# A change to a kernel

A Trainium2 kernel in raw Bass. Each change is traced through the code before it is run; then its result is given, and at the end why.

## The inputs

From the reference program:

~~~python
D_MODEL = 1024
BATCH = 1
SEQ = 256
DEPTH = 2
DEC_BATCH = 8
DEC_SEQ = 8
PAST_LEN = 256
PAGE_SIZE = 128
N_EVEN = (DEPTH + 1) // 2
N_ODD = DEPTH // 2
A_HEADS = 8
A_KV_HEADS = 2
A_HEAD_DIM = D_MODEL // 16
A_WIDTH = A_HEADS * A_HEAD_DIM
ROT_DIM = A_HEAD_DIM // 4
ROPE_THETA = 500000.0
IDX_HEADS = 4
IDX_DIM = A_HEAD_DIM
TOPK_MAX = 256
Q_BLOCK = 128
RET_HEADS = 4
RET_HEAD_DIM = D_MODEL // 8
RET_WIDTH = RET_HEADS * RET_HEAD_DIM
RET_THETA = 10000.0
RET_CHUNK = 128
D_RNN = D_MODEL
RG_BLOCKS = 8
RG_BLOCK_W = D_RNN // RG_BLOCKS
CONV_W = 4
RG_C = 8.0
D_FF = 128 * ((8 * D_MODEL // 3 + 127) // 128)
EPS = 1e-6
N_MOD = 9
EVEN_SIZES = (A_WIDTH, A_KV_HEADS * A_HEAD_DIM, A_KV_HEADS * A_HEAD_DIM, IDX_HEADS * IDX_DIM, IDX_HEADS, IDX_DIM,
              RET_WIDTH, RET_WIDTH, RET_WIDTH, RET_WIDTH)
P_EVEN = sum(EVEN_SIZES)
kernel_name = 'hybrid_dsa_retention_rglru_step'
~~~

The reference program's inputs, by name, type and shape:

~~~text
x_prompt: float32 [1, 256, 1024]
x_sample: float32 [8, 8, 1024]
cache_k: float32 [1, 20, 128, 2, 64]
cache_v: float32 [1, 20, 128, 2, 64]
cache_kidx: float32 [1, 20, 128, 64]
state_ret: float32 [1, 8, 4, 128, 128]
state_conv: float32 [1, 8, 3, 1024]
state_rglru: float32 [1, 8, 1024]
page_table: int32 [8, 2]
c_prompt: float32 [1, 1024]
c_sample: float32 [8, 1024]
w_ada: float32 [2, 1024, 9216]
b_ada: float32 [2, 9216]
g_pre: float32 [2, 3, 1024]
g_post: float32 [2, 3, 1024]
w_ffn_gate: float32 [2, 2, 1024, 2816]
w_ffn_up: float32 [2, 2, 1024, 2816]
w_ffn_down: float32 [2, 2, 2816, 1024]
w_in_even: float32 [1, 1024, 3140]
w_out_even: float32 [1, 1024, 1024]
w_in_odd: float32 [1, 1024, 2048]
w_out_odd: float32 [1, 1024, 1024]
conv_w: float32 [1, 4, 1024]
conv_b: float32 [1, 1024]
w_rg_a: float32 [1, 8, 128, 128]
b_rg_a: float32 [1, 1024]
w_rg_x: float32 [1, 8, 128, 128]
b_rg_x: float32 [1, 1024]
rg_lambda: float32 [1, 1024]
~~~

## The kernel

This version passes the check below. Parts that the changes do not touch are left out, as marked.

~~~python
from contextlib import ExitStack
import numpy as np
import concourse.bass as bass
from concourse import mybir
P = 128
F32 = mybir.dt.float32
F32R = mybir.dt.float32r
I32 = mybir.dt.int32
ALU = mybir.AluOpType
ACT = mybir.ActivationFunctionType
AX = mybir.AxisListType.X
D = 1024
KC = D // P
PTOK = 256
NB, NT = 8, 8
STOK = NB * NT
TOK = PTOK + STOK
NCOND = 1 + NB
# ... lines 19 to 22 left out
NMOD = 9
ADA_COLS = 256
A_SLOTS = 6
A_UNITS = 2 * NMOD
CH_L = NMOD * KC
EPS = 1e-6
# ... lines 29 to 32 left out
NH, NKV = 8, 2
NR = NH // NKV
# ... lines 35 to 55 left out
W_BASE = {}
_n = 0
for _stage, _count in (("gate0", FC), ("down0", 2 * KC), ("even_in", EVEN_IN_TILES),
                       ("even_out", OUT_TILES), ("gate1", FC), ("down1", 2 * KC),
                       ("gate2", FC), ("down2", 2 * KC), ("odd_in", ODD_IN_TILES),
                       ("odd_out", OUT_TILES), ("gate3", FC), ("down3", 2 * KC)):
# ... lines 62 to 68 stand in the diff
    return [(stage, "root", EXTRA), (stage, "spread", KC - EXTRA + others)]
ADA_PLAN += into("even_in")
# ... lines 71 to 85 left out
assert _n == KC * A_UNITS, _n
def pieces_of(stage):
# ... lines 88 to 97 stand in the diff
EXTRA_AT = {p: (stage, q) for stage in EXTRA_STAGES for q, p in enumerate(ADA_PIECES[stage, "root"])}
A_RANK = {p: r for r, p in enumerate(p for p in range(KC * A_UNITS)
# ... lines 100 to 102 left out
CR = 2
TN = 107
TC = (0, TN, TOK - TN)
NTC = len(TC)
# ... lines 107 to 109 left out
        self.eng, self.sem, self.n = eng, sem, 0
    def did(self, ins):
        ins.then_inc(self.sem, 1)
        self.n += 1
        return self.n
    def wait(self, at=None):
        self.eng.wait_ge(self.sem, self.n if at is None else at)
# ... lines 117 to 124 left out
def row(ap3, i):
    if isinstance(i, int):
        return ap3[i]
    return ap3[bass.ds(i, 1), :, :].rearrange("o p n -> p (o n)")
def build(nc, t):
    with ExitStack() as ctx:
        sems = {}
        def sem(name):
            if name not in sems:
                sems[name] = ctx.enter_context(nc.semaphore(name))
            return sems[name]
        def sb(name, shape, dt=F32):
            return ctx.enter_context(nc.sbuf_tensor(name, shape, dt))
# ... lines 138 to 154 left out
        xn_hi = sb("xn_hi", [P, KC, TOK], F32R)
        xn_lo = sb("xn_lo", [P, KC, TOK], F32R)
# ... lines 157 to 174 left out
        a_raw = sb("a_raw", [P, A_SLOTS, 4 * ADA_COLS])
        modT = sb("modT", [P, 2 * CH_L, NCOND])
        ada_row = sb("ada_row", [P, A_ROWS, ADA_COLS])
        c32 = sb("c32", [P, KC, 32])
        b_ada = sb("b_ada", [P, 2 * CH_L])
        g_pre = sb("g_pre", [P, 6, KC])
        g_post = sb("g_post", [P, 6, KC])
        rms3 = sb("rms3", [TN, NTC])
        ry3 = sb("ry3", [TN, NTC])
        rx3 = sb("rx3", [TN, NTC])
        s3 = sb("s3", [TN, NTC])
        mean_x = sb("mean_x", [TN, NTC])
        eps = sb("eps", [P, 1])
        warm = sb("warm", [P, 1])
        sqacc = sb("sqacc", [P, TOK])
# ... lines 190 to 196 stand in the diff
        cT = sb("cT", [P, KC, NCOND])
        lam = sb("lam", [P, KC])
        sp = [sb(f"sp{i}", [P, KC]) for i in range(5)]
        ps = ctx.enter_context(nc.psum_tensor("ps", [P, 8, 512], F32))
        B_ADA, B_MOD, B_STAT = (4, 7), 5, 6
        def phase():
            stack = ExitStack()
            return stack, lambda name, shape, dt=F32: stack.enter_context(nc.sbuf_tensor(name, shape, dt))
# ... lines 205 to 209 left out
        stack, pb = phase()
# ... lines 211 to 216 left out
        stack, pb = phase()
        sums_out = moment_buffers("o", pb)
        ex_out = pb("ex_out", [P, EXTRA, 4 * ADA_COLS])
# ... lines 220 to 225 stand in the diff
        perm = pb("perm", [P, P])
# ... lines 227 to 251 left out
        stack, pb = phase()
# ... lines 253 to 274 left out
        w_landed = [[sem(f"w_landed{s}{h}") for h in range(2)] for s in range(2)]
# ... lines 276 to 282 stand in the diff
        a_used = sem("a_used")
        row_ready = sem("row_ready")
        c_zero = sem("c_zero")
        sel_done = sem("sel_done")
        mod_ready = sem("mod_ready")
        coef_ready = sem("coef_ready")
        sil_ready = sem("sil_ready")
        gu_free = sem("gu_free")
        mid_high = sem("mid_high")
# ... lines 292 to 295 left out
        y_evac = sem("y_evac")
# ... lines 297 to 304 left out
        xr_ready = sem("xr_ready")
        xmod_ready, scaled_s = sem("xmod_ready"), sem("scaled_s")
# ... lines 307 to 317 stand in the diff
        SUB = {"down0": 0, "even_out": 1, "down1": 2, "down2": 3, "odd_out": 4, "down3": 5}
        PREP = {"gate0": 0, "even_in": 1, "even_out": 2, "gate1": 3, "gate2": 4, "odd_in": 5,
                "odd_out": 6, "gate3": 7}
        PNORM = {"gate0": 0, "even_in": 1, "gate1": 2, "gate2": 3, "odd_in": 4, "gate3": 5}
        def scale_at(sub, k):
            return CH_L * (sub // 3) + (3 * (sub % 3) + 1) * KC + k
        def shift_at(sub, k):
            return CH_L * (sub // 3) + (3 * (sub % 3)) * KC + k
# ... lines 326 to 345 left out
        B_YSUM, B_MOMENTS, B_RY, B_RX = 2, 3, 6, 5
        ODD_OUT_BANKS = (0, 1, 2, 3, 0, 1, 2, 0)
        def x_stat(prep):
            return 2 * PNORM[prep] + 1
        def y_stat(stage):
            return 2 * SUB[stage] + 2
        def per_sample(ap2):
            return ap2.unsqueeze(2).to_broadcast([P, NB, NT])
        def tokens(ap2):
            return ap2.rearrange("p (b t) -> p b t", b=NB)
        p_evac = sem("p_evac")
        rope_mm, crossed = sem("rope_mm"), sem("crossed")
        rope_done = sem("rope_done")
        perm_in, rope_in = sem("perm_in"), sem("rope_in")
        even_in_dma, even_const = sem("even_in_dma"), sem("even_const")
        PB = 4
# ... lines 362 to 388 left out
        N_PU = 2 * NR
# ... lines 390 to 395 left out
        def logit_banks(u):
# ... lines 397 to 399 left out
            first = 4 if u == N_PU else 0
            return ps[:, first:first + 2, 0:nk]
# ... lines 402 to 407 stand in the diff
            gp.wait_ge(w_high, 2 * n + h + 1)
            gp.tensor_tensor(w_lo[n % 2][:, cols], w_raw[:, n % 2, cols], w_hi[n % 2][:, cols].bitcast(F32),
                             ALU.subtract).then_inc(w_split, 1)
        def boundary(gp, stage, loaded=0):
# ... lines 412 to 416 left out
        def extra_load(gp, stage):
            if stage == "gate1":
                gp.wait_ge(xn_ready, 8 * (PREP["even_out"] + 1))
                gp.wait_ge(kvo_stored, 16 * 3)
# ... lines 421 to 427 stand in the diff
                   "gate3": W_BASE["odd_in"] + ODD_IN_TILES}
        def samples(gp, stage, k):
            sub = PNORM[stage]
            fs = tokens(f[:, k, PTOK:TOK])
            gp.wait_ge(xr_ready, 8 * sub + k + 1)
            gp.tensor_tensor(fs, fs, per_sample(modT[:, scale_at(sub, k), 1:NCOND]), ALU.mult).then_inc(scaled_s, 1)
            gp.wait_ge(scaled_s, (KC - 2) * (sub - 1) + k - 1)
            gp.tensor_tensor(fs, fs, per_sample(modT[:, shift_at(sub, k), 1:NCOND]), ALU.add).then_inc(xmod_ready, 1)
        def ada_load(gp, pieces):
# ... lines 437 to 443 stand in the diff
            for b in range(NB):
                for pg in range(2):
                    page = gp.value_load(pages[0:1, 2 * b + pg:2 * b + pg + 1], min_val=0, max_val=N_PHYS - 1)
                    gp.dma_start(cached[:, b, :, PAGE * pg:PAGE * (pg + 1)],
                                 row(t["pages_kv"], page).rearrange("p (x n) -> p x n", x=3)).then_inc(even_in_dma, 16)
            gp.wait_ge(p_evac, PB + EVEN_BLOCKS)
            gp.wait_ge(rope_done, CR + 16)
# ... lines 451 to 708 left out
        def act_even(act, steps, split_w, n_half, ada_copy):
# ... lines 710 to 748 left out
            def spread(h):
                act.wait_ge(tr_k, h + 1)
                if h:
                    act.wait_ge(kvs_done, h)
                act.activation(kt[:, 0:2, :], ps[:, 0, 0:2 * P].rearrange("p (c n) -> p c n", c=2), ACT.Copy,
                               scale=kdec[:, 0, h:h + 1])
                act.activation(kt[:, 2, :], ps[:, 0, 2 * P:3 * P], ACT.Copy,
                               scale=kdec[:, 1, h:h + 1]).then_inc(kt_ready, 1)
# ... lines 757 to 763 left out
            def turned(u):
# ... lines 765 to 770 left out
                if len(chunks) == 3:
                    last = act.activation(pT[0:STOK, u % 2, 4 * P:6 * P], ps[0:STOK, 2, 0:2 * P], ACT.Copy)
                last.then_inc(pt_ready, 1)
# ... lines 774 to 780 stand in the diff
                act.wait_ge(kv_done, h + 1)
                if h:
                    act.wait_ge(s2_ready, h)
                act.activation(s1[:, :], ps[:, 2, 0:P], ACT.Copy).then_inc(s1_ready, 1)
# ... lines 785 to 805 left out
            for i, k in enumerate(EVEN_OUT_ORDER):
                if i % 4 == 0:
                    act.wait_ge(o_ready, i // 4 + 1)
                act.activation(xn_hi[:, k, :], f[:, k, :], ACT.Copy).then_inc(xn_high, 1)
        def rectify(act, x_):
            act.wait_ge(ix_done, x_ + 1)
            if x_ >= 2:
                act.wait_ge(relu_used, x_ - 1)
# ... lines 814 to 820 stand in the diff
                src = proj[:, b, :]
# ... lines 822 to 825 left out
                dve.tensor_tensor(src, src, rope_b[:, par, :], ALU.add).then_inc(rope_done, 1)
            def rotate(b, r, par, kind):
                dve.wait_ge(p_evac, PB + b + 1)
                src = proj[:, b, :]
# ... lines 830 to 860 left out
            for b in range(0, EVEN_BLOCKS, 2):
# ... lines 862 to 869 left out
                if b == 8:
# ... lines 871 to 873 left out
                    dve.wait_ge(rope_done, CR + 8)
                    for r in range(NR):
                        dve.tensor_copy(qsm[:, :, r, :], tokens(proj[:, B_Q + r, PTOK:TOK]))
                    for s in range(2):
                        rows = slice(HD * s, HD * (s + 1))
# ... lines 879 to 885 stand in the diff
                    dve.wait_ge(wis_mm, 1)
# ... lines 887 to 889 left out
                    dve.reduce_sum(wis1[:, :], wis[:, :, :], axis=AX).then_inc(wis_ready, 1)
# ... lines 891 to 942 left out
            def invert(h):
                dve.wait_ge(ovar_ready, h + 1)
                dve.reciprocal(proj[:, RK[h], :], proj[:, RK[h], :]).then_inc(orec_ready, 1)
# ... lines 946 to 1027 left out
            def low(i, k):
                dve.wait_ge(xn_high, 8 * PREP["even_out"] + i + 1)
                dve.tensor_tensor(xn_lo[:, k, :], f[:, k, :], xn_hi[:, k, :].bitcast(F32), ALU.subtract)\
                   .then_inc(xn_ready, 1)
# ... lines 1032 to 1277 left out
            def low(k):
                dve.wait_ge(xn_high, 8 * PREP["odd_out"] + k + 1)
                dve.tensor_tensor(out_lo[:, k, :], f[:, k, :], out_hi[:, k, :].bitcast(F32), ALU.subtract)\
                   .then_inc(xn_ready, 1)
# ... lines 1282 to 1314 left out
        def _(sp_):
            def load_w(src, tile, n, width=2048, only=(0, 1)):
                s = slot(n)
                for h in only:
                    cols = halves(width)[h]
# ... lines 1320 to 1356 stand in the diff
                gate_loops(sp_, ff, body)
# ... lines 1358 to 1367 left out
            def lent_loads():
                pieces = pieces_of("attention")
                for i, p in enumerate(pieces):
                    q = i % LENT
                    if i < 4:
                        sp_.wait_ge(w_split, CR + 2 * (W_BASE["even_out"] + q // 2))
                    elif i < LENT:
                        if i == 4:
                            sp_.wait_ge(w_used, CR + W_BASE["even_out"])
# ... lines 1377 to 1383 stand in the diff
            proj_loads("even_in", 0, range(2))
            even_constants(sp_)
# ... lines 1386 to 1404 left out
        def _(pe):
            def three_passes(out, s, w_at, xhi, xlo, start, stop):
                hi = w_hi[s][:, w_at:w_at + P]
                pe.matmul(out, hi, xhi, start=start, stop=False)
                pe.matmul(out, hi, xlo, start=False, stop=False)
                return pe.matmul(out, w_lo[s][:, w_at:w_at + P], xhi, start=False, stop=stop)
            def w_half(n, h):
                pe.wait_ge(w_split, CR + 2 * n + h + 1)
# ... lines 1413 to 1423 left out
            def two_tiles(stage, signal_half=False, behind=2):
# ... lines 1425 to 1430 left out
                for y_, k in order:
                    if k == 0 and stage == "odd_out":
                        pe.wait_ge(o_evac, 2 * KC - 2 + 2 * y_)
                    if y_ == 0:
                        ada_pieces(stage, ("first", k))
                        pe.wait_ge(xn_ready, 8 * PREP[stage] + k + 1)
# ... lines 1437 to 1443 left out
                    if k == KC - 1:
                        last.then_inc(w_used, 1)
# ... lines 1446 to 1456 stand in the diff
                        out, cols = 4, slice(0, ADA_COLS)
                    elif p in EXTRA_AT:
                        q = EXTRA_AT[p][1]
                        pe.wait_ge(ex_landed[q], 16 * (EXTRA_STAGES.index(stage) + 1))
                        part = extra_slot(stage, q)
                    else:
                        r = A_RANK[p]
                        pe.wait_ge(a_landed[r % A_SLOTS], 16 * ((r - 2 * KC) // A_SLOTS + 1))
                        part = a_raw[:, r % A_SLOTS, :]
# ... lines 1466 to 1482 stand in the diff
                    pe.wait_ge(mod_ready, units[0])
                for y_, u in enumerate(units):
                    pe.wait_ge(row_ready, u + 1)
# ... lines 1486 to 1492 stand in the diff
                    at_ = WIDE * (col + c)
                    last = pe.matmul(ps[0:TN, bank, at_:at_ + WIDE], src[:, c0:c0 + TN], ones_d[:, 0:WIDE],
                                     start=(start and c == 0), stop=(stop and c == NTC - 1))
                return last
            def spread(s, r3, bank):
                pe.wait_ge(rstd_ready, s)
                for c, c0 in enumerate(TC):
                    last = pe.matmul(ps[:, bank, c0:c0 + TN], r3[:, c:c + 1].to_broadcast([TN, P]),
                                     ident[0:TN, 0:TN], start=True, stop=True)
                last.then_inc(r_ready, 1)
            def stat_x(prep):
                pe.wait_ge(sqx_added, 1)
                token_sums(B_YSUM, 0, sqacc[:, :], True, True).then_inc(stat_done, 1)
# ... lines 1506 to 1512 left out
            def stats(stage, prep):
# ... lines 1514 to 1533 left out
                ada_pieces(prep, "spread")
            def gate_up(ff):
# ... lines 1536 to 1541 stand in the diff
                        return
                    for j in range(2):
# ... lines 1544 to 1546 left out
                        pe.wait_ge(gu_free, CR + p - 1)
# ... lines 1548 to 1581 left out
            def out_projection(stage):
# ... lines 1583 to 1597 left out
                if stage == "odd_out":
# ... lines 1599 to 1601 left out
                    for q in range(4, KC):
                        n, h = W_BASE[stage] + q // 2, q % 2
                        w_half(n, h)
                        pe.wait_ge(y_evac, CR + 8 * SUB[stage] + (q - 3 if q < 7 else 5))
# ... lines 1606 to 1608 left out
                        last.then_inc(half_used if h == 0 else w_used, 1)
                    return
                body(0, True)
                with pe.Fori(1, 2) as i:
# ... lines 1613 to 1628 stand in the diff
            pe_even(pe, three_passes, w_half, two_tiles, ada_pieces, ada_transpose)
# ... lines 1630 to 1644 left out
        def _(act):
            def sqrt_table():
                act.activation(warm[:, :], eps[:, :], ACT.Sqrt)
            def split_w(n, s, width=2048, only=(0, 1), used=True):
                if used:
                    act.wait_ge(w_used, CR + n - 1)
                for h in only:
                    cols = halves(width)[h]
                    act.wait_ge(w_landed[s][h], 16 * (half_of(n) + 1))
                    act.activation(w_hi[s][:, cols], w_raw[:, s, cols], ACT.Copy).then_inc(w_high, 1)
# ... lines 1655 to 1657 left out
            def ada_copy(*units):
                for u in units:
                    act.wait_ge(a_used, KC * (u + 1))
                    if u >= A_ROWS:
                        act.wait_ge(sel_done, u - A_ROWS + 1)
                    src = ps[:, 4, 0:ADA_COLS] if 6 <= u < 10 else ps[:, B_ADA[u % 2], 0:ADA_COLS]
                    act.activation(ada_row[:, u % A_ROWS, :], src, ACT.Copy).then_inc(row_ready, 1)
            def ahead(stage, only=(0, 1)):
                split_w(W_BASE[stage] + 1, (W_BASE[stage] + 1) % 2, only=only)
# ... lines 1667 to 1669 left out
            def root_front():
                act.wait_ge(stat_done, 1)
                act.activation(rms3[:, :], ps[0:TN, B_YSUM, 0:WIDE * NTC:WIDE], ACT.Sqrt, bias=eps[0:TN, 0:1]).then_inc(rms_ready, 1)
            def root_x(prep):
                act.wait_ge(mean_ready, PNORM[prep])
                act.activation(rms3[:, :], mean_x[:, :], ACT.Sqrt, bias=eps[0:TN, 0:1]).then_inc(rms_ready, 1)
            def roots(stage, prep):
                root_y(stage)
                square_f(stage, KC - 1)
                ahead(prep, (0,))
                root_x(prep)
# ... lines 1681 to 1700 stand in the diff
                    for j in range(2):
# ... lines 1702 to 1753 left out
            def out_projection(stage, done):
                act.wait_ge(coef_ready, 2 * SUB[stage] + 2)
                for i in range(OUT_TILES):
# ... lines 1757 to 1765 left out
                    square_f(stage, 2 * i)
# ... lines 1767 to 1789 stand in the diff
            modulate("even_in")
            act_even(act, steps, split_w, n_half, ada_copy)
# ... lines 1792 to 1811 left out
        def _(dve):
            def split_w(n, s, width=2048, only=(0, 1)):
                for h in only:
                    cols = halves(width)[h]
                    dve.wait_ge(w_high, 2 * n + h + 1)
                    dve.tensor_tensor(w_lo[s][:, cols], w_raw[:, s, cols], w_hi[s][:, cols].bitcast(F32),
                                      ALU.subtract).then_inc(w_split, 1)
            def ada_bias(stage, i):
                units = turns(stage, i)
                if units:
                    dve.wait_ge(sel_done, units[-1] + 1)
                for y_, u in enumerate(units):
                    dst, bias = modT[:, KC * u:KC * (u + 1), :], b_ada[:, KC * u:KC * (u + 1)]
                    src = ps[:, B_MOD, 8 * y_ * NCOND:8 * (y_ + 1) * NCOND]
                    dve.tensor_tensor(dst.rearrange("p (g c) n -> p c g n", g=4),
                                      src.rearrange("p (c g n) -> p c g n", c=2, g=4),
                                      bias.rearrange("p (g c) -> p c g", g=4).unsqueeze(3)
                                      .to_broadcast([P, 2, 4, NCOND]), ALU.add).then_inc(mod_ready, 1)
            def scale_factors(sub):
                dve.wait_ge(mod_ready, mod_units(sub, 1))
                m = modT[:, scale_at(sub, 0):scale_at(sub, KC), :]
                dve.scalar_tensor_tensor(m, m, 1.0, g_pre[:, sub, :].unsqueeze(2).to_broadcast([P, KC, NCOND]),
                                         ALU.add, ALU.mult).then_inc(coef_ready, 1)
                dve.wait_ge(coef_ready, 2 * sub + 1)
# ... lines 1836 to 1844 left out
            def ahead(stage, only=(0, 1)):
                split_w(W_BASE[stage] + 1, (W_BASE[stage] + 1) % 2, only=only)
            def invert(s, r3):
                dve.wait_ge(rms_ready, s)
                dve.reciprocal(r3[:, :], rms3[:, :]).then_inc(rstd_ready, 1)
# ... lines 1850 to 1869 left out
            def normed(prep, stage=None):
                j, sub = PREP[prep], PNORM[prep]
                def low(k):
                    dve.wait_ge(xn_high, 8 * j + k + 1)
                    dve.tensor_tensor(xn_lo[:, k, :], f[:, k, :], xn_hi[:, k, :].bitcast(F32), ALU.subtract)\
                       .then_inc(xn_ready, 1)
                def scaled(k):
                    dve.wait_ge(x_ready, 8 * (sub - 1) + k + 1)
                    dve.tensor_tensor(f[:, k, :], x[:, k, :], ps[:, B_RX, 0:TOK], ALU.mult).then_inc(xr_ready, 1)
# ... lines 1879 to 1882 left out
                def sample_scale(k0, n=1):
                    dve.wait_ge(xr_ready, 8 * sub + k0 + n)
                    steps.did(samples(scale_at, ALU.mult, k0, n))
                def sample_shift(k0, n=1):
                    steps.wait()
                    samples(shift_at, ALU.add, k0, n).then_inc(xmod_ready, n)
# ... lines 1889 to 1906 left out
                def residual(*ks):
                    for k in ks:
                        add(k)
# ... lines 1910 to 1930 stand in the diff
                grown(3)
                invert(x_stat(prep), rx3)
                grown(4)
                residual(0, 1)
                dve.wait_ge(r_ready, x_stat(prep))
# ... lines 1936 to 2026 left out
            def out_projection(stage, done):
                gate_factors(SUB[stage])
                for i in range(OUT_TILES):
# ... lines 2030 to 2040 left out
                    dve.wait_ge(w_used, CR + n + 1)
                    add_ff(stage, 2 * i)
                    leave_with_moments(stage, 1, 2 * i + 1)
            def sum_squares():
                for k in range(1, KC):
                    dve.wait_ge(sqx_ready, k + 1)
                    if k > 1:
                        steps.wait()
                    steps.did(dve.tensor_tensor(sqacc[:, :], sqacc[:, :] if k > 1 else sqx[:, 0, :], sqx[:, k, :],
# ... lines 2050 to 2069 stand in the diff
                steps.wait()
                steps.did(dve.tensor_tensor(u[:, :], u[:, :], acc[:, :], ALU.mult))
# ... lines 2072 to 2083 left out
                steps.did(dve.scalar_tensor_tensor(acc[:, :], acc[:, :], 2.0, w[:, :], ALU.mult, ALU.add))
                steps.wait()
# ... lines 2086 to 2114 stand in the diff
            normed("gate2", "down1")
# ... lines 2116 to 2128 left out
            for k in range(KC):
                grow(k)
                if k:
                    add(k - 1)
# ... lines 2133 to 2142 stand in the diff
            ada_load(gp, ADA_PIECES["gate1", 9])
# ... lines 2144 to 2149 left out
def tables():
    pos = np.concatenate([np.arange(PTOK), np.tile(PAST + np.arange(NT), NB)]).astype(np.float32)
    step = np.concatenate([np.arange(PTOK) % P, np.tile(np.arange(NT), NB)]).astype(np.float32)
# ... lines 2153 to 2159 stand in the diff
    inv_a = np.power(np.float32(500000.0), -np.arange(0, 16, 2, dtype=np.float32) / np.float32(16))
    inv_r = np.power(np.float32(10000.0), -np.linspace(0.0, 1.0, 64, dtype=np.float32))
    for kind, starts, half, inv in ((0, (0, HD), 8, inv_a), (1, (0,), 64, inv_r)):
# ... lines 2163 to 2201 left out
def lay_out(a):
# ... lines 2203 to 2207 left out
    d["g_pre"] = a["g_pre"].reshape(6, KC, P).transpose(2, 0, 1)
# ... lines 2209 to 2215 stand in the diff
    d["down"] = wd.transpose(0, 4, 1, 3, 2, 5).reshape(N_FFN * 2 * KC, P, HFC * P)
# ... lines 2217 to 2219 left out
    cols = []
# ... lines 2221 to 2234 left out
    cols = r(D, D) + r(0, D)
# ... lines 2236 to 2279 left out
~~~

## The check

Each version is built for the chip and then run in the instruction-level simulator with its race detector on. The run must end, and the outputs must be finite and agree with the reference within bounds. A version can fail by a data race, a semaphore race, a deadlock, NaN or inf, wrong values, a read of memory that it has not written, or a refusal by the build. The simulator fills memory that was never written with NaN and refuses most reads of bytes that still belong to an earlier tile.

## Change 1, to the kernel above

~~~diff
--- before.py
+++ after.py
@@ -62,7 +62,7 @@
     W_BASE[_stage] = _n
     _n += _count
 W_TILES = _n
-ADA_PLAN = [("front", 0, KC), ("front", 1, 4), ("front", 2, 4)]
+ADA_PLAN = [("front", c, 2) for c in range(KC)]
 ADA_PLAN += [("gate0", c, 4) for c in (3, 7, 11, 15, 19)] + [("down0", 1, 4)]
 EXTRA = 4
 def into(stage, others=0):
@@ -88,10 +88,11 @@
     return [p for (s, _), ps_ in ADA_PIECES.items() if s == stage for p in ps_]
 def at_pieces(stage, i):
     return ADA_PIECES.get((stage, i), ())
-ADA_TURNS = {("front", 1): [0], ("front", 2): [1], ("gate0", 8): [2], ("gate0", 16): [3], ("down0", 2): [4],
+ADA_TURNS = {("gate0", 8): [2], ("gate0", 16): [3], ("down0", 2): [4],
              ("attention", 0): [5, 6, 7, 8, 9], ("gate1", 0): [10], ("gate1", 13): [11], ("gate2", 0): [12],
              ("gate2", 13): [13], ("odd_tail", 0): [14], ("odd_out", 0): [15, 16], ("gate3", 0): [17]}
 A_ROWS = 6
+FRONT_OWN = 5
 def turns(stage, i):
     return ADA_TURNS.get((stage, i), ()) if isinstance(i, int) else ()
 EXTRA_STAGES = ("even_in", "gate1", "gate2", "odd_in", "gate3")
@@ -190,7 +191,8 @@
         sq2 = sb("sq2", [P, 2, TOK])
         ident = sb("ident", [P, P])
         ones_d = sb("ones_d", [P, P])
-        sel4 = sb("sel4", [P, 4 * NCOND])
+        sel4 = sb("sel4", [P, 5 * NCOND])
+        b_ada1 = sb("b_ada1", [P, KC])
         spl8 = sb("spl8", [P, KC])
         spl8n = sb("spl8n", [P, KC])
         pages = sb("pages", [1, 2 * NB], I32)
@@ -220,6 +222,7 @@
         stack.close()
         stack, pb = phase()
         sqx = pb("sqx", [P, KC, TOK])
+        front = pb("front", [P, FRONT_OWN, 8 * ADA_COLS])
         stack.close()
         stack, pb = phase()
         proj = pb("proj", [P, EVEN_BLOCKS, TOK])
@@ -276,7 +279,8 @@
         w_high = sem("w_high")
         w_split = sem("w_split")
         w_used = sem("w_used")
-        a_first = [sem(f"a_first{s}") for s in range(A_SLOTS)]
+        fr_landed = [sem(f"fr_landed{c}") for c in range(KC)]
+        fr_row, fr_sel, fr_mod = sem("fr_row"), sem("fr_sel"), sem("fr_mod")
         a_landed = [sem(f"a_landed{s}") for s in range(A_SLOTS)]
         ex_landed = [sem(f"ex_landed{q}") for q in range(EXTRA)]
         a_lent = [sem(f"a_lent{s}") for s in range(LENT)]
@@ -307,11 +311,11 @@
         xn_high = sem("xn_high")
         xn_ready = sem("xn_ready")
         const_in, sel_in, bada_in = sem("const_in"), sem("sel_in"), sem("bada_in")
-        x_in = sem("x_in")
+        x_in = [sem(f"x_in{h}") for h in range(2)]
         sqx_added = sem("sqx_added")
         c_in, c_silu = sem("c_in"), sem("c_silu")
-        sp_e, sp_done = sem("sp_e"), sem("sp_done")
-        lam_in = sem("lam_in")
+        sp_e, sp_x, sp_done = sem("sp_e"), sem("sp_x"), sem("sp_done")
+        late_in = sem("late_in")
         out_done = sem("out_done")
         dve_step = sem("dve_step")
         act_step = sem("act_step")
@@ -402,6 +406,11 @@
         def lent(q):
             cols = slice(1024 * (q % 2), 1024 * (q % 2 + 1))
             return w_raw[:, q // 2, cols] if q < 4 else (lent_hi, lent_lo)[q // 2 - 2][:, cols]
+        def front_slot(c):
+            if c < FRONT_OWN:
+                return front[:, c, :]
+            first = 2 * c % A_SLOTS
+            return a_raw[:, first:first + 2, :].rearrange("p a n -> p (a n)")
         def low_ahead(gp, stage, h):
             n = W_BASE[stage] + 1
             cols = halves(2048)[h]
@@ -421,7 +430,7 @@
             else:
                 gp.wait_ge(w_used, CR + XN_LAST[stage])
             for q, p in enumerate(ADA_PIECES[stage, "root"]):
-                gp.dma_start(extra_slot(stage, q), row(t["ada"], p)).then_inc(ex_landed[q], 16)
+                gp.dma_start(extra_slot(stage, q), row(t["ada"], p - 2 * KC)).then_inc(ex_landed[q], 16)
         def extra_slot(stage, q):
             return (ex_out if stage == "gate1" else ex_xn)[:, q, :]
         XN_LAST = {"even_in": W_BASE["gate0"] + FC, "gate2": W_BASE["gate1"] + FC, "odd_in": W_BASE["gate2"] + FC,
@@ -437,7 +446,7 @@
             for p in pieces:
                 r = A_RANK[p]
                 gp.wait_ge(a_used, A_HELD[r - A_SLOTS] + 1)
-                gp.dma_start(a_raw[:, r % A_SLOTS, :], row(t["ada"], p)).then_inc(a_landed[r % A_SLOTS], 16)
+                gp.dma_start(a_raw[:, r % A_SLOTS, :], row(t["ada"], p - 2 * KC)).then_inc(a_landed[r % A_SLOTS], 16)
         def gp_even(gp):
             gp.wait_ge(xn_ready, 8 * (PREP["even_in"] + 1))
             gp.dma_start(ropet, t["rope"]).then_inc(rope_in, 16)
@@ -774,7 +783,8 @@
             act.wait_ge(p_evac, PB + EVEN_BLOCKS)
             act.wait_ge(even_in_dma, 16 * EVEN_DMAS)
             act.wait_ge(even_const, 16 * EVEN_CONSTS)
-            act.activation(warm[:, :], eps[:, :], ACT.Exp)
+            act.wait_ge(sp_e, 1)
+            act.activation(sp[1][:, :], sp[0][:, :], ACT.Exp, scale=-1.0).then_inc(sp_x, 1)
             for h in range(RH):
                 spread(h)
                 exponents(2 * h)
@@ -814,7 +824,7 @@
             bank, width = ((7, 4 * P), (6, 4 * P), (7, 4 * P), (6, KEYS_S), (7, KEYS_S))[x_]
             act.activation(relu[:, x_ % 2, 0:width], ps[:, bank, 0:width], ACT.Relu, scale=HD ** -0.5)\
                .then_inc(relu_ready, 1)
-        def dve_even(dve, steps, split_w, softplus, ada_bias):
+        def dve_even(dve, steps, split_w, softplus_start, ada_bias):
             base = W_BASE["even_in"]
             def rotate_halves(b, par):
                 dve.wait_ge(p_evac, PB + b + 1)
@@ -879,7 +889,7 @@
                         for c in range(2):
                             last = dve.tensor_copy(qiz[rows, :, 2 * s + c, :], tokens(proj[rows, B_QI + c, PTOK:TOK]))
                     last.then_inc(qiz_ready, 1)
-                    softplus()
+                    softplus_start()
                     dve.wait_ge(even_in_dma, 16 * EVEN_DMAS)
                     dve.wait_ge(even_const, 16 * EVEN_CONSTS)
                 elif b == 12:
@@ -1320,37 +1330,36 @@
                     if not (isinstance(n, int) and n < 2):
                         sp_.wait_ge(w_split, CR + 2 * n + h - 3)
                     sp_.dma_start(w_raw[:, s, cols], row(src, tile)[:, cols]).then_inc(w_landed[s][h], 16)
-            def load_a(p):
-                sp_.wait_ge(a_used, p - A_SLOTS + 1) if p >= A_SLOTS else None
-                sp_.dma_start(a_raw[:, p % A_SLOTS, :], row(t["ada"], p)).then_inc(a_first[p % A_SLOTS], 16)
+            def load_front(c):
+                sp_.dma_start(front_slot(c), row(t["front"], c)).then_inc(fr_landed[c], 16)
             def slot(n):
                 return n % 2 if isinstance(n, int) else n_slot[0]
             n_slot = [0]
             def at_slot(s):
                 n_slot[0] = s
             sp_.dma_start(cT[:, :, :], t["cT"].rearrange("k p c -> p k c")).then_inc(c_in, 16)
-            for p in range(A_SLOTS):
-                load_a(p)
-            sp_.dma_start(x[:, :, :], t["x"].rearrange("k p n -> p k n")).then_inc(x_in, 16)
-            for dst, src in ((g_pre[:, :, :], t["g_pre"]),
-                             (g_post[:, :, :], t["g_post"]), (ident[:, :], t["ident"]),
-                             (ones_d[:, :], t["ones_d"]),
-                             (pages[:, :], t["pages"])):
-                sp_.dma_start(dst, src).then_inc(const_in, 16)
+            sp_.dma_start(ident[:, :], t["ident"]).then_inc(const_in, 16)
+            sp_.dma_start(ones_d[:, :], t["ones_d"]).then_inc(const_in, 16)
+            for h in range(2):
+                half = slice(h * KC // 2, (h + 1) * KC // 2)
+                sp_.dma_start(x[:, half, :], t["x"][half].rearrange("k p n -> p k n")).then_inc(x_in[h], 16)
             sp_.dma_start(sel4[:, :], t["sel4"]).then_inc(sel_in, 16)
             sp_.dma_start(b_ada[:, :], t["b_ada"]).then_inc(bada_in, 16)
-            sp_.dma_start(lam[:, :], t["lam"]).then_inc(lam_in, 16)
-            for p in range(A_SLOTS, 14):
-                load_a(p)
-            load_w(t["gu"], 0, 0, only=(0,))
-            for p in range(14, 2 * KC):
-                load_a(p)
-            load_w(t["gu"], 0, 0, only=(1,))
+            sp_.dma_start(g_pre[:, :, :], t["g_pre"]).then_inc(bada_in, 16)
+            load_front(0)
+            load_w(t["gu"], 0, 0)
+            load_front(1)
+            load_front(2)
+            load_w(t["gu"], 1, 1)
+            for c in range(3, KC):
+                load_front(c)
+            for dst, src in ((g_post[:, :, :], t["g_post"]), (pages[:, :], t["pages"]), (lam[:, :], t["lam"])):
+                sp_.dma_start(dst, src).then_inc(late_in, 16)
             def gate_loads(ff):
                 stage = f"gate{ff}"
                 def body(i, first=False):
                     for j in range(2):
-                        if first and j == 0 and ff == 0:
+                        if first and ff == 0:
                             continue
                         at_slot((W_BASE[stage] + j) % 2)
                         load_w(t["gu"], FC * ff + 2 * i + j, W_BASE[stage] + 2 * i + j)
@@ -1377,7 +1386,7 @@
                             sp_.wait_ge(st_landed, 16)
                     else:
                         sp_.wait_ge(a_used, p - LENT + 1)
-                    sp_.dma_start(lent(q), row(t["ada"], p)).then_inc(a_lent[q], 16)
+                    sp_.dma_start(lent(q), row(t["ada"], p - 2 * KC)).then_inc(a_lent[q], 16)
                 sp_.wait_ge(a_used, pieces[-1] + 1)
             gate_loads(0)
             down_loads(0)
@@ -1446,11 +1455,7 @@
             def ada_pieces(stage, i):
                 for p in at_pieces(stage, i):
                     u, k = divmod(p, KC)
-                    if p < 2 * KC:
-                        if p >= 12:
-                            fill(4 if p == 14 else 2, P)
-                        pe.wait_ge(a_first[p % A_SLOTS], 16 * (p // A_SLOTS + 1))
-                    elif stage == "attention":
+                    if stage == "attention":
                         n = p - pieces_of(stage)[0]
                         pe.wait_ge(a_lent[n % LENT], 16 * (n // LENT + 1))
                         part = lent(n % LENT)
@@ -1466,17 +1471,71 @@
                     if stage != "attention":
                         if k == 0 and u >= 2:
                             pe.wait_ge(row_ready, u - 1)
-                        if p < 2 * KC:
-                            part = a_raw[:, p % A_SLOTS, :]
                         out, cols = B_ADA[u % 2], slice(0, ADA_COLS)
                     for g in range(4):
                         last = pe.matmul(ps[32 * g:32 * (g + 1), out, cols], c32[:, k, :],
                                          part[:, ADA_COLS * g:ADA_COLS * (g + 1)],
                                          start=(k == 0), stop=(k == KC - 1))
                     last.then_inc(a_used, 1)
-            def fill(n, cols):
+            def fill(n):
                 for _ in range(n):
-                    pe.matmul(ps[:, 3, 0:cols], ident[:, :], x[:, 0, 0:cols], start=True, stop=True)
+                    pe.matmul(ps[:, 3, 0:TOK], ident[:, :], x[:, 0, :], start=True, stop=True)
+            def front_sums(c):
+                pe.wait_ge(fr_landed[c], 16)
+                part = front_slot(c)
+                for k in range(KC):
+                    g = k % 4
+                    last = pe.matmul(ps[32 * g:32 * (g + 1), B_ADA[c % 2], 0:ADA_COLS], c32[:, k, :],
+                                     part[:, ADA_COLS * k:ADA_COLS * (k + 1)], start=(k < 4), stop=(k >= 4))
+                    if g == 3:
+                        last.then_inc(a_used, 1)
+            def front_turn(c):
+                pe.wait_ge(fr_row, c + 1)
+                for h in range(2):
+                    col = (2 * c + h) * NCOND
+                    last = pe.matmul(ps[:, B_MOD, col:col + NCOND], ada_row[:, c % A_ROWS, h * P:(h + 1) * P],
+                                     sel4[:, 4 * NCOND:5 * NCOND], start=True, stop=True)
+                last.then_inc(fr_sel, 1)
+            def front_stage():
+                n = W_BASE["gate0"]
+                def tile(y_, k):
+                    if y_ == 0:
+                        pe.wait_ge(xn_ready, k + 1)
+                    for b in range(2):
+                        if k == 0:
+                            w_half(n + y_, b)
+                        last = three_passes(ps[:, 2 * y_ + b, 0:TOK], (n + y_) % 2, (b * KC + k) * P, xn_hi[:, k, :],
+                                            xn_lo[:, k, :], k == 0, k == KC - 1)
+                    if k == KC - 1:
+                        last.then_inc(w_used, 1)
+                pe.wait_ge(const_in, 16 * 2)
+                pe.wait_ge(x_in[0], 16)
+                fill(3)
+                stat_x("gate0")
+                front_sums(0)
+                pe.wait_ge(sel_in, 16)
+                spread(x_stat("gate0"), rx3, B_RY)
+                front_turn(0)
+                fill(4)
+                front_sums(1)
+                tile(0, 0)
+                front_turn(1)
+                front_sums(2)
+                tile(0, 1)
+                front_turn(2)
+                front_sums(3)
+                tile(0, 2)
+                front_turn(3)
+                tile(1, 0)
+                for c in range(4, KC):
+                    front_sums(c)
+                    tile(1, c - 3)
+                    front_turn(c)
+                    tile(0, c - 1)
+                tile(1, KC - 3)
+                tile(0, KC - 1)
+                tile(1, KC - 2)
+                tile(1, KC - 1)
             def ada_transpose(stage, i):
                 units = turns(stage, i)
                 if units and units[0]:
@@ -1486,7 +1545,8 @@
                     for c in range(2):
                         col = (8 * y_ + 4 * c) * NCOND
                         last = pe.matmul(ps[:, B_MOD, col:col + 4 * NCOND],
-                                         ada_row[:, u % A_ROWS, c * P:(c + 1) * P], sel4[:, :], start=True, stop=True)
+                                         ada_row[:, u % A_ROWS, c * P:(c + 1) * P],
+                                         sel4[:, 0:4 * NCOND], start=True, stop=True)
                     last.then_inc(sel_done, 1)
             def token_sums(bank, col, src, start, stop):
                 for c, c0 in enumerate(TC):
@@ -1536,6 +1596,8 @@
                 stage = f"gate{ff}"
                 def body(i, first=False):
                     if first:
+                        if ff == 0:
+                            return
                         pe.wait_ge(gu_free, CR + FC * ff)
                         two_tiles(stage)
                         ada_transpose(stage, 0)
@@ -1613,16 +1675,8 @@
                     body(i)
             pe.sem_inc(w_used, CR)
             pe.wait_ge(c_silu, 1)
-            ada_pieces("front", 0)
-            pe.wait_ge(const_in, 16 * 5)
-            stat_x("gate0")
-            ada_pieces("front", 1)
-            pe.wait_ge(sel_in, 16)
-            ada_transpose("front", 1)
-            spread(x_stat("gate0"), rx3, B_RY)
-            ada_pieces("front", 2)
-            ada_transpose("front", 2)
-            fill(3, TOK)
+            pe.sem_inc(sel_done, 2)
+            front_stage()
             gate_up(0)
             down(0)
             stats("down0", "even_in")
@@ -1681,20 +1735,43 @@
                 ahead(prep, (1,))
             def squares_x(prep):
                 for k in range(KC):
+                    act.wait_ge(x_in[2 * k // KC], 16)
                     act.activation(sqx[:, k, :], x[:, k, :], ACT.Square).then_inc(sqx_ready, 1)
+            def modulated(sub, k):
+                act.wait_ge(xr_ready, 8 * sub + k + 1)
+                steps.did(act.activation(f[:, k, 0:PTOK], f[:, k, 0:PTOK], ACT.Identity,
+                                         scale=modT[:, scale_at(sub, k), 0:1],
+                                         bias=modT[:, shift_at(sub, k), 0:1]))
+                steps.wait()
+                act.wait_ge(xmod_ready, 8 * sub + k + 1)
+                act.activation(xn_hi[:, k, :], f[:, k, :], ACT.Copy).then_inc(xn_high, 1)
             def modulate(prep):
                 sub = PNORM[prep]
                 act.wait_ge(coef_ready, 2 * sub + 1)
                 for k in range(KC):
-                    act.wait_ge(xr_ready, 8 * sub + k + 1)
-                    steps.did(act.activation(f[:, k, 0:PTOK], f[:, k, 0:PTOK], ACT.Identity,
-                                             scale=modT[:, scale_at(sub, k), 0:1],
-                                             bias=modT[:, shift_at(sub, k), 0:1]))
-                    steps.wait()
-                    act.wait_ge(xmod_ready, 8 * sub + k + 1)
-                    act.activation(xn_hi[:, k, :], f[:, k, :], ACT.Copy).then_inc(xn_high, 1)
-                    if sub == 0 and k in (1, 3):
-                        ahead(prep, (k // 2,))
+                    modulated(sub, k)
+            def front_stage():
+                def copied(c):
+                    act.wait_ge(a_used, 2 * c + 2)
+                    if c >= A_ROWS:
+                        act.wait_ge(fr_sel, c - A_ROWS + 1)
+                    act.activation(ada_row[:, c % A_ROWS, :], ps[:, B_ADA[c % 2], 0:ADA_COLS], ACT.Copy)\
+                       .then_inc(fr_row, 1)
+                def chunk(c):
+                    act.wait_ge(fr_mod, 2 * c + 2)
+                    modulated(0, c)
+                copied(0)
+                split_w(0, 0, only=(0,))
+                chunk(0)
+                split_w(0, 0, only=(1,))
+                copied(1)
+                chunk(1)
+                copied(2)
+                split_w(1, 1)
+                chunk(2)
+                for c in range(3, KC):
+                    copied(c)
+                    chunk(c)
             def gate_up(ff):
                 stage = f"gate{ff}"
                 def body(i, first=False):
@@ -1767,23 +1844,16 @@
                     act.wait_ge(w_used, CR + n + 1)
                     leave(stage, q + 1, 1, 2 * i + 1)
             steps = Steps(act, act_step)
-            for s_, v in ((mid_high, CR), (p_evac, PB)):
+            for s_, v in ((mid_high, CR), (p_evac, PB), (row_ready, 2)):
                 act.sem_inc(s_, v)
             act.wait_ge(c_in, 16)
             act.wait_ge(c_zero, 1)
             act.activation(c32[:, :, 0:NCOND], cT[:, :, :], ACT.Silu).then_inc(c_silu, 1)
             n_half[0] = 0
-            act.wait_ge(x_in, 16)
             squares_x("gate0")
-            act.wait_ge(sp_e, 1)
-            steps.did(act.activation(sp[1][:, :], sp[0][:, :], ACT.Exp, scale=-1.0))
             sqrt_table()
             root_front()
-            ada_copy(*turns("front", 1))
-            split_w(0, 0, only=(0,))
-            ada_copy(*turns("front", 2))
-            split_w(0, 0, only=(1,))
-            modulate("gate0")
+            front_stage()
             gate_up(0)
             down(0)
             roots("down0", "even_in")
@@ -1910,21 +1980,6 @@
                 def grown(*ks):
                     for k in ks:
                         grow(k)
-                if sub == 0:
-                    sample_scale(0, 2)
-                    sample_shift(0, 2)
-                    sample_scale(2, 6)
-                    low(0)
-                    sample_shift(2, 6)
-                    split_w(0, 0, only=(1,))
-                    low(1)
-                    ahead(prep, (0,))
-                    low(2)
-                    low(3)
-                    ahead(prep, (1,))
-                    for k in range(4, KC):
-                        low(k)
-                    return
                 dve.wait_ge(r_ready, y_stat(stage))
                 grown(0, 1, 2)
                 mean_square(stage, prep)
@@ -2050,20 +2105,63 @@
                                                 ALU.add))
                 steps.wait()
                 dve.sem_inc(sqx_added, 1)
-            def scale_x():
+            def front_stage():
+                def scaled(k):
+                    dve.tensor_tensor(f[:, k, :], x[:, k, :], ps[:, B_RY, 0:TOK], ALU.mult).then_inc(xr_ready, 1)
+                def moved(c):
+                    dve.wait_ge(fr_sel, c + 1)
+                    own = ps[:, B_MOD, 2 * c * NCOND:2 * (c + 1) * NCOND]
+                    dve.tensor_scalar(modT[:, shift_at(0, c), :], own[:, 0:NCOND], b_ada[:, shift_at(0, c):shift_at(0, c) + 1],
+                                      None, ALU.add).then_inc(fr_mod, 1)
+                    dve.scalar_tensor_tensor(modT[:, scale_at(0, c), :], own[:, NCOND:2 * NCOND], b_ada1[:, c:c + 1],
+                                             g_pre[:, 0, c:c + 1].to_broadcast([P, NCOND]), ALU.add, ALU.mult)\
+                       .then_inc(fr_mod, 1)
+                    dve.wait_ge(fr_mod, 2 * c + 2)
+                    dve.wait_ge(xr_ready, c + 1)
+                    fs = tokens(f[:, c, PTOK:TOK])
+                    steps.did(dve.tensor_tensor(fs, fs, per_sample(modT[:, scale_at(0, c), 1:NCOND]), ALU.mult))
+                    steps.wait()
+                    dve.tensor_tensor(fs, fs, per_sample(modT[:, shift_at(0, c), 1:NCOND]), ALU.add)\
+                       .then_inc(xmod_ready, 1)
+                def low(k):
+                    dve.wait_ge(xn_high, k + 1)
+                    dve.tensor_tensor(xn_lo[:, k, :], f[:, k, :], xn_hi[:, k, :].bitcast(F32), ALU.subtract)\
+                       .then_inc(xn_ready, 1)
+                dve.wait_ge(bada_in, 32)
+                steps.did(dve.tensor_scalar(b_ada1[:, :], b_ada[:, scale_at(0, 0):scale_at(0, KC)], 1.0, None, ALU.add))
+                invert(x_stat("gate0"), rx3)
                 dve.tensor_copy(mean_x[:, :], ps[0:TN, B_YSUM, 0:WIDE * NTC:WIDE])
+                steps.wait()
                 dve.wait_ge(r_ready, x_stat("gate0"))
-                for k in range(KC):
-                    dve.tensor_tensor(f[:, k, :], x[:, k, :], ps[:, B_RY, 0:TOK], ALU.mult).then_inc(xr_ready, 1)
+                scaled(0)
+                moved(0)
+                split_w(0, 0, only=(0,))
+                scaled(1)
+                low(0)
+                split_w(0, 0, only=(1,))
+                scaled(2)
+                moved(1)
+                scaled(3)
+                low(1)
+                scaled(4)
+                moved(2)
+                split_w(1, 1, only=(0,))
+                low(2)
+                split_w(1, 1, only=(1,))
+                for k in range(3, KC):
+                    moved(k)
+                    if k + 2 < KC:
+                        scaled(k + 2)
+                    low(k)
             def softplus_start():
                 z, w = sp[0], sp[2]
-                dve.wait_ge(lam_in, 16)
+                dve.wait_ge(late_in, 16 * 3)
                 steps.did(dve.tensor_scalar(w[:, :], lam[:, :], -1.0, None, ALU.mult))
                 steps.wait()
                 dve.tensor_tensor(z[:, :], w[:, :], lam[:, :], ALU.max).then_inc(sp_e, 1)
             def softplus():
                 u, w, s2_, acc = sp[1:]
-                dve.wait_ge(act_step, 2)
+                dve.wait_ge(sp_x, 1)
                 steps.did(dve.tensor_scalar(s2_[:, :], u[:, :], 2.0, None, ALU.add))
                 steps.wait()
                 steps.did(dve.reciprocal(acc[:, :], s2_[:, :]))
@@ -2086,29 +2184,23 @@
                 steps.did(dve.tensor_scalar(spl8[:, :], acc[:, :], -8.0, None, ALU.mult))
                 dve.tensor_scalar(spl8n[:, :], acc[:, :], 8.0, None, ALU.mult).then_inc(sp_done, 1)
             steps = Steps(dve, dve_step)
-            for s_, v in ((w_split, CR), (gu_free, CR), (y_evac, CR), (rope_done, CR)):
+            for s_, v in ((w_split, CR), (gu_free, CR), (y_evac, CR), (rope_done, CR), (mod_ready, 2),
+                          (coef_ready, 1)):
                 dve.sem_inc(s_, v)
+            dve.memset(eps[:, :], EPS)
             dve.memset(c32[:, :, :], 0.0).then_inc(c_zero, 1)
-            dve.memset(eps[:, :], EPS)
             sum_squares()
-            softplus_start()
-            dve.wait_ge(const_in, 16 * 5)
-            dve.wait_ge(bada_in, 16)
-            invert(x_stat("gate0"), rx3)
-            ada_bias("front", 1)
-            scale_x()
-            split_w(0, 0, only=(0,))
-            ada_bias("front", 2)
-            scale_factors(0)
-            normed("gate0")
+            front_stage()
+            dve.wait_ge(late_in, 16 * 3)
             gate_up(0)
             down(0)
             invert(y_stat("down0"), ry3)
             normed("even_in", "down0")
-            dve_even(dve, steps, split_w, softplus, ada_bias)
+            dve_even(dve, steps, split_w, softplus_start, ada_bias)
             out_projection("even_out", EVEN_IN_TILES)
             invert(y_stat("even_out"), ry3)
             normed("gate1", "even_out")
+            softplus()
             gate_up(1)
             down(1)
             invert(y_stat("down1"), ry3)
@@ -2133,10 +2225,10 @@
             add(KC - 1)
         @block.gpsimd
         def _(gp):
-            gp.wait_ge(w_landed[1][1], 16)
+            gp.wait_ge(fr_landed[KC - 1], 16)
             ada_load(gp, pieces_of("gate0") + pieces_of("down0"))
             boundary(gp, "even_in")
-            gp.wait_ge(const_in, 16 * 5)
+            gp.wait_ge(late_in, 16 * 3)
             gp_even(gp)
             gp.wait_ge(pv_done, len(UNITS))
             boundary(gp, "gate1")
@@ -2153,7 +2245,8 @@
     own = np.repeat(np.arange(NB), NT)
     tok = np.tile(np.arange(NT), NB)
     out = {"ident": np.eye(P), "ones_d": np.full((P, P), 1.0 / D), "ones_h": np.full((P, P), 1.0 / P),
-           "sel4": np.kron(np.eye(4), np.eye(32, NCOND))}
+           "sel4": np.concatenate([np.kron(np.eye(4), np.eye(32, NCOND)), np.kron(np.ones((4, 1)), np.eye(32, NCOND))],
+                                  axis=1)}
     perm = np.zeros((P, P))
     rope = np.zeros((P, 4, TOK))
     rope[:, 0] = 1.0
@@ -2209,7 +2302,9 @@
     d["g_post"] = a["g_post"].reshape(6, KC, P).transpose(2, 0, 1)
     d["pages"] = a["page_table"].reshape(1, 2 * NB).astype(np.int32)
     w = a["w_ada"].reshape(2, KC, P, NMOD, 4 * ADA_COLS)
-    d["ada"] = w.transpose(0, 3, 1, 2, 4).reshape(KC * A_UNITS, P, 4 * ADA_COLS)
+    d["ada"] = w.transpose(0, 3, 1, 2, 4).reshape(KC * A_UNITS, P, 4 * ADA_COLS)[2 * KC:]
+    first = w[0, :, :, 0:2].reshape(KC, P, 2, KC, P)
+    d["front"] = first.transpose(3, 1, 0, 2, 4).reshape(KC, P, 2 * KC * P)
     gu = np.stack([a["w_ffn_gate"].reshape(N_FFN, KC, P, FC, P), a["w_ffn_up"].reshape(N_FFN, KC, P, FC, P)])
     d["gu"] = gu.transpose(1, 4, 3, 0, 2, 5).reshape(N_FFN * FC, P, 2 * KC * P)
     wd = a["w_ffn_down"].reshape(N_FFN, 2, HFC, P, KC, P)
~~~

### Trace

1. The hunks, in order.
 - ADA_PLAN's front becomes 8 entries of 2. ADA_TURNS loses the front turns. FRONT_OWN is 5.
 - `sel4` grows to 45 columns; `b_ada1`, `front` (phase of `sqx`), `fr_landed`, `fr_row`, `fr_sel`, `fr_mod`, two `x_in`, `sp_x` and `late_in` are new; `a_first` and `lam_in` go.
 - `front_slot` maps chunks to `front` or to pairs of `a_raw` slots. All `ada` rows shift by 2*KC.
 - Attention's warm Exp becomes the real Exp. DVE starts softplus at b == 8 and finishes it before `gate_up(1)`.
 - SP reorders its loads; PE, ACT and DVE each get a `front_stage`. Base increments are added to `mod_ready`, `coef_ready`, `row_ready` and `sel_done`. `tables` and `lay_out` change.

2. Layout. `first` has axes (k, p, unit, c, j); the transpose (3,1,0,2,4) gives column 256k + 128*unit + j of chunk c. `front_sums` reads `ADA_COLS * k` onward, 256 columns, contraction block k. Unit 0 is the shift (`shift_at(0,c)` = c) and unit 1 the scale (`scale_at(0,c)` = 8 + c). The widths agree: 8*256 = 2048.

3. Do the partial sums add up? k = 0..3 start quadrants 0..3 of the bank and k = 4..7 add to them. The four open groups lie in different quadrants; the Trainium skill's PSUM page says the clearing is per bank and quadrant. The turn multiplies by `np.kron(np.ones((4, 1)), np.eye(32, NCOND))`, which sums rows 32g + cond over g. Columns 9..31 of `c32` are zero from the memset. Each turn starts its own 9 columns at 2c*9 or (2c+1)*9, ending at 144. Clearing bits leaves the data of other columns intact, and nothing accumulates later. The result is right.

4. Values. `moved` computes shift = own + b, and scale = (own + b_ada1)*g_pre with b_ada1 = b + 1, the same as `scale_factors`. `b_ada` index 8u + c matches the old order, in which 256g + 128c gave chunk 2g + c. `b_ada` and `g_pre` are covered by `bada_in` 32, the full sum of two DMAs. `b_ada1` is covered by the `steps.wait()` before `scaled(0)`. One operand is in PSUM and the rest in SBUF, which VectorE may take.

5. `a_raw` slots: c = 5 uses 4,5; c = 6 uses 0,1; c = 7 uses 2,3. The first GpSimd load, piece 16, goes into slot 4 and waits, with rank 16 and A_HELD[10] = 10, for `a_used` 11. `a_used` rises at k = 3 and k = 7, so 11 is chunk 5 after k = 3, exactly its first 1024 columns, which are slot 4. Slot 5 waits for 12, slot 0 for 13, slot 3 for 16. Matmuls complete in program order, so the count is a sound release. `a_landed` is still first used by rank 16. The line defining A_HELD is left out, but pieces 0..15 keep their order.

6. Bank 5: can turn c+1 collide with DVE reading turn c? `front_turn(c+1)` waits `fr_row` c+2, which comes from `copied(c+1)`. ACT issues that after `chunk(c)`, whose first line waits `fr_mod` 2c+2, both DVE reads. For c = 7, unit 2's turn waits `mod_ready` 2, already met by the base increment. However, PE has passed `tile(0, 7)` by then, which waits `xn_ready` 8, from `low(7)` after `moved(7)`. Closed.

7. Banks 4 and 7: `front_sums(c)` rewrites the bank of c-2. PE has by then passed `front_turn(c-1)`, which waits `fr_row` c. Unit 2's pieces come after `fr_row` 8, so the trivially met `row_ready` 1 does no harm. Unit 4 waits `row_ready` 3, which is 2 + unit 2. `ada_row` slots 0 and 1 are reused at c = 6, 7 under `fr_sel` 1 and 2. Unit 6 needs only `sel_done` 1, but its `a_used` 56 follows every front turn in PE order.

8. Banks 2, 3, 6. Bank 2 is read by ACT's root, then by DVE's `mean_x` copy after `rms_ready` 1, so those two are apart. `tile(1, 0)` writes bank 2 after `front_turn(3)`, which follows DVE's `moved(0)` and hence the copy. The fills use bank 3, which no engine reads there. Bank 6 is read only by DVE's `scaled`. The last, `scaled(7)`, precedes `low(7)`, on which PE waits.

9. Is there a cycle among the three streams? First trip: PE sums chunk 0, then waits the root through DVE's `invert` and spreads. ACT after `root_front` does `copied(0)` on `a_used` 2, then PE turns 0. DVE `moved(0)` takes `fr_sel` 1, ACT splits half 0 and does `chunk(0)`, DVE splits and does `low(0)`. ACT's half 1 gives `w_high` 2, DVE gives `w_split` CR+2, and `tile(0,0)` runs. `front_turn(1)` needs `copied(1)` on `a_used` 4, already summed.
 Trip 2: `tile(0,2)` needs `low(2)`, behind DVE's split on `w_high` 3. ACT gives that after `copied(2)`, needing `a_used` 6; `chunk(2)` needs `fr_sel` 3, issued before `tile(0,2)`.
 Middle, c = 5: `tile(1,2)`, turn 5, `tile(0,4)` needs `moved(4)`, whose `fr_sel` 5 came at c = 4. `scaled(5)` and `scaled(6)` run at k = 3 and 4, ahead of use.
 Last: `tile(1,5)`, `tile(0,7)`, `tile(1,6)`, `tile(1,7)`; `low(7)` depends on turn 7, already issued. No cycle.

10. Are all products formed? Tile 0 takes k = 0,1,2,3..6,7 and tile 1 takes 0,1..4,5,6,7, each k after its tile 0 partner, so `xn_ready` holds. `w_used` gets CR+1 then CR+2 in order. Weight column (b*KC + k)*P matches the `gu` layout. Whether banks 2*y_ + b match `two_tiles` rests on left-out lines.

11. Weight loads: tiles 0 and 1 now load in the preamble and the loop's first trip skips both. PE's first trip returns for ff 0. `split_w(1,1)` on ACT waits `w_used` CR, given by the base increment, and both halves' `w_landed` reach 16. Tile 2 waits `w_split` CR+1+h, which is met.

12. RAW on f: ACT writes columns 0..255, DVE the samples. ACT's copy waits its own step and `xmod_ready`; `low` waits `xn_high`. `x` halves 4..7 reach DVE through `sqx_ready`, whose squares waited `x_in[1]`. `eps` is written before the memset that signals `c_zero`, so `sqrt_table` is covered. Counts of `xr_ready`, `xmod_ready`, `xn_high` and `xn_ready` all end at 8.

13. Softplus: ACT waits `sp_e` once all blocks are evacuated; DVE raises it at b == 8 and needs nothing later from ACT for that. `sp_x` is waited before `u` is read. `act_step` no longer carries the constant 2. `late_in` is always waited at 48, its full sum, and covers `g_post`, `pages` and `lam`.

14. Phase memory: `front` adds 40 KiB beside 10 KiB of `sqx`, aliasing other phases. The total cannot be formed. The attention phase with `proj` and `cached` looks of that size or larger. Visible writers of those phases start after PE work that follows `front_sums(4)`.

15. Every suspicion met closes. The riskiest new access is the bank 5 turn against DVE's read, closed by `act.wait_ge(fr_mod, 2 * c + 2)` standing before the next `copied`. What remains is unseen: the banks of `two_tiles`, other callers of `fill` or waiters on `const_in`, and space. The forecast is a pass.

Verdict before the run: it passes the check (chance of passing: 84 in 100).

### Result

The version passed the check. It also gave the right result on a Trainium2 chip.

## Why change 1 passed

A near version failed with a semaphore race:

~~~text
SemaphoreRace: Activation (I-9615) waits for semaphore $171 x_in >= 16, which can be met by SP (I-55) (incremented it to 16) and also by SP (I-56) (incremented it to 32): on hardware the wait may pass after either.
~~~

From that version to this one:

~~~diff
--- before.py
+++ after.py
@@ -312,5 +312,5 @@
         xn_ready = sem("xn_ready")
         const_in, sel_in, bada_in = sem("const_in"), sem("sel_in"), sem("bada_in")
-        x_in = sem("x_in")
+        x_in = [sem(f"x_in{h}") for h in range(2)]
         sqx_added = sem("sqx_added")
         c_in, c_silu = sem("c_in"), sem("c_silu")
@@ -1343,5 +1343,5 @@
             for h in range(2):
                 half = slice(h * KC // 2, (h + 1) * KC // 2)
-                sp_.dma_start(x[:, half, :], t["x"][half].rearrange("k p n -> p k n")).then_inc(x_in, 16)
+                sp_.dma_start(x[:, half, :], t["x"][half].rearrange("k p n -> p k n")).then_inc(x_in[h], 16)
             sp_.dma_start(sel4[:, :], t["sel4"]).then_inc(sel_in, 16)
             sp_.dma_start(b_ada[:, :], t["b_ada"]).then_inc(bada_in, 16)
@@ -1510,5 +1510,5 @@
                         last.then_inc(w_used, 1)
                 pe.wait_ge(const_in, 16 * 2)
-                pe.wait_ge(x_in, 16)
+                pe.wait_ge(x_in[0], 16)
                 fill(3)
                 stat_x("gate0")
@@ -1736,5 +1736,5 @@
             def squares_x(prep):
                 for k in range(KC):
-                    act.wait_ge(x_in, 16 * (1 + 2 * k // KC))
+                    act.wait_ge(x_in[2 * k // KC], 16)
                     act.activation(sqx[:, k, :], x[:, k, :], ACT.Square).then_inc(sqx_ready, 1)
             def modulated(sub, k):
@@ -2188,6 +2188,6 @@
                           (coef_ready, 1)):
                 dve.sem_inc(s_, v)
+            dve.memset(eps[:, :], EPS)
             dve.memset(c32[:, :, :], 0.0).then_inc(c_zero, 1)
-            dve.memset(eps[:, :], EPS)
             sum_squares()
             front_stage()
~~~

The first half of `x` can be read before the second has landed, so the two loads, which nothing orders, need separate completion counts. SP issues both DMAs without a wait between them. The loop line ending in `.then_inc(x_in[h], 16)` gives each its own semaphore. ACT's `act.wait_ge(x_in[2 * k // KC], 16)` selects `x_in[0]` for k = 0..3 and `x_in[1]` for k = 4..7, and PE's `pe.wait_ge(x_in[0], 16)` covers its fill over chunk 0. Each wait asks for the full sum of one DMA.

The near version raised one `x_in` twice. The message names ACT's I-9615, waiting for `x_in >= 16`, and SP's I-55 (to 16) and I-56 (to 32) as alternatives. ACT's `16 * (1 + 2 * k // KC)` is 16 for k = 0..3, so that wait did not identify the first half.

The rule comes from the message and from the Trainium skill's DMA page. A DMA adds to its semaphore from up to 16 engines that finish independently, so two DMAs in flight on one semaphore can fill each other's count, leaving stale bytes. PE's old `x_in >= 16` had the same form, though the message names only ACT's. The diff also moves `dve.memset(eps[:, :], EPS)` ahead of the memset that signals `c_zero`, so that ACT's wait on `c_zero` covers its later reads of `eps`; the message does not concern that line. Harm from the near version on a chip was not run; the page makes it possible.

The trace in hindsight. The forecast was right. Steps 6 to 9 decided it: the bank handoffs, the `a_used` counts and the order of the three streams recount correctly. Step 12 cites `x_in[1]` but never asks whether one half's increments could satisfy the other half's wait, and it leaves PE's `x_in[0]` wait out, so the risk the near version met was passed over. Step 5 rested on the left-out definition of `A_HELD`, step 10 on the banks of `two_tiles`, and step 14 on a space total that could not be formed. The pass, with the right result on a chip, settles those doubts for this version.

To carry over. When a load is split so that a reader may start on the first part, check that each DMA in flight has its own semaphore, or that every wait asks for the full sum of all DMAs on the shared one, or that each increment a wait does not count is ordered after that wait or after the increments it counts.
